# Two-layer conditioned transformer backbone with pooling, attention and squared-ReLU MLPs

A Trainium2 kernel in Tile, and a series of changes to it. Each change is traced through the code, then its result is given.

The kernel runs 512 latent and 256 context tokens through a pooling layer with an MLP and then an attention layer with an MLP, each modulated by vectors computed from `c` and `c_ctx`. MLP and attention weights arrive by DMA in `rawp` tiles, are split into high and low F32R halves, and meet on the Tensor engine as three products, with seven-product sums replacing eight in the inner MLP loops. Sums form in `psA` (two slots of two banks) and `psB` (four slots of one bank) and collect in `acc`, seen as `accv`. `Steps` sorts calls by time to set the order in which the code is traced; Tile derives the semaphores and slot waits from that order. Side work for later modulation is dealt out one `ada_step` at a time inside `mlp0`.

## The inputs

The reference program's inputs, by name, type and shape:

~~~text
x: float32 [1, 512, 1024]
c: float32 [1, 1024]
ctx: float32 [1, 256, 1024]
c_ctx: float32 [1024]
w_ada: float32 [2, 1024, 6144]
b_ada: float32 [2, 6144]
g_mix_pre: float32 [2, 1024]
g_mix_post: float32 [2, 1024]
g_mlp_pre: float32 [2, 1024]
g_mlp_post: float32 [2, 1024]
w_pool: float32 [1, 4, 256, 256]
pool_scale: float32 [1, 1024]
w_qkv: float32 [1, 1024, 1536]
g_q: float32 [1, 128]
g_k: float32 [1, 128]
w_o: float32 [1, 1024, 1024]
w_mlp_in: float32 [2, 1024, 4096]
w_mlp_out: float32 [2, 4096, 1024]
~~~

## The kernel

This version passes the check below. Parts that the changes do not touch are left out, as marked.

~~~python
from contextlib import ExitStack
import numpy as np
import concourse.bass as bass
from concourse import mybir
from concourse._compat import with_exitstack
from concourse.masks import make_identity
F32 = mybir.dt.float32
F32R = mybir.dt.float32r
BF16 = mybir.dt.bfloat16
AF = mybir.ActivationFunctionType
ALU = mybir.AluOpType
AX = mybir.AxisListType
PSUM = bass.MemoryType.PSUM
P = 128
D = 1024
KT = D // P
LAT = 512
CTX = 256
TOK = LAT + CTX
NL = LAT // P
NT = TOK // P
FF = 4096
NG = FF // 256
HD = 128
NQ = 8
NKV = 2
EPS = 1e-6
HALO = 8
BW = P + 2 * HALO
SEGS = ((0, LAT), (LAT, CTX))
SH1, SC1, GT1, SH2, SC2, GT2 = range(6)
TC_OPTS = dict(schedule_with_timeline_sim=True)
class Steps:
    def __init__(self):
        self.items = []
    def at(self, t, fn, *args):
        self.items.append((t, len(self.items), fn, args))
    def run(self):
        for _, _, fn, args in sorted(self.items, key=lambda z: z[:2]):
            fn(*args)
@with_exitstack
def backbone(ctx: ExitStack, tc, x, c, ctx_in, c_ctx, w_ada, b_ada, g_mix_pre, g_mix_post,
# ... lines 43 to 46 left out
    const = ctx.enter_context(tc.tile_pool(name="const", bufs=1))
    small = ctx.enter_context(tc.tile_pool(name="small", bufs=8))
    rawp = ctx.enter_context(tc.tile_pool(name="rawp", bufs=3, side="right"))
    tmp = ctx.enter_context(tc.tile_pool(name="tmp", bufs=3, side="right"))
    phase0 = ctx.enter_context(tc.tile_pool(name="phase0", bufs=1, side="right")).tile([P, 8], F32, name="phase0")
    held = [ExitStack(), ExitStack()]
    def residents(stack):
        pool = stack.enter_context(tc.tile_pool(name="residents", bufs=1, side="right"))
        return (pool.tile([P, NT, D], F32, name="xr"), pool.tile([P, 2, D], F32, name="gate"),
                pool.tile([P, D], BF16, name="junk"))
    xr, gate, junk = residents(held[0])
    psA = ctx.enter_context(tc.tile_pool(name="psA", bufs=2, space=PSUM))
    psB = ctx.enter_context(tc.tile_pool(name="psB", bufs=4, space=PSUM))
    spill = ctx.enter_context(tc.tile_pool(name="spill", bufs=1, space=bass.MemoryType.DRAM)).tile([P, NT, D], F32, name="spill")
    acc = const.tile([P, NT * D], F32, name="acc")
    ident = const.tile([P, P], F32, name="ident")
    cols = const.tile([P, 128], F32, name="cols")
    gpc = const.tile([P, 32], F32, name="gpc")
    cond = const.tile([P, KT, 32], F32, name="cond")
    sel = const.tile([P, 32], F32, name="sel")
    mods = [const.tile([P, 48, 2], F32, name=f"mods{i}") for i in range(2)]
    avec = [[const.tile([P, KT, 2], F32, name=f"avec{i}{s}") for s in range(2)] for i in range(2)]
    nhalf = const.tile([P, 4], F32, name="nhalf")
    grow = const.tile([P, 2, HD], F32, name="grow")
    ra = const.tile([P, 2 * KT * TOK], F32R, name="ra")
    rb = const.tile([P, 10240], F32R, name="rb")
    phase = ctx.enter_context(tc.tile_pool(name="phase", bufs=1)).tile([P, 40], F32, name="phase")
    eps = phase[:, 0:1]
    rawe = ExitStack()
    pools = [rawe.enter_context(tc.tile_pool(name="rawe", bufs=4))]
    unit, pinned = [rb[:, 6144:10240]], [True]
    def open_units():
        rawe.close()
        pools[0] = rawp
        units = ctx.enter_context(tc.tile_pool(name="units", bufs=1)).tile([P, 2 * 4096], F32R, name="units")
        unit.extend(units[:, 4096 * i: 4096 * (i + 1)] for i in range(2))
    hH = ra[:, 0:KT * TOK].rearrange("p (k n) -> p k n", n=TOK)
    hL = ra[:, KT * TOK:].rearrange("p (k n) -> p k n", n=TOK)
    accv = acc.rearrange("p (t n) -> p t n", n=D)
    def raw_load(src, width, pool=None):
        t = (pool or pools[0]).tile([P, 2048], F32, tag="raw", name="raw")
        d = sy.dma_start(t.rearrange("p (a b) -> p a b", b=width), src)
        if pinned[0]:
            tc.keep_in_program_order(d)
        return t
    def work_tile():
        return tmp.tile([P, D], F32, tag="t", name="work")
    def sm_tile(tag):
        return small.tile([P, 8], F32, tag=tag, name=tag, bufs=2 if tag == "gc" else 8)
    def split_halves(raw, hi, lo):
        for q in range(2):
            z = slice(1024 * q, 1024 * q + 1024)
            sc.copy(hi[:, z], raw[:, z])
            ve.tensor_tensor(out=lo[:, z], in0=raw[:, z], in1=hi[:, z], op=ALU.subtract)
    def split(raw, hi, lo, pin=False, pool_hi=False, pool_lo=False, q=None):
        if q is not None:
            raw, hi, lo = (z[:, 512 * q:512 * q + 512] for z in (raw, hi, lo))
        a = gp.tensor_copy(hi, raw) if pool_hi else sc.copy(hi, raw)
        if pin:
            tc.keep_in_program_order(a)
        b = (gp if pool_lo else ve).tensor_tensor(out=lo, in0=raw, in1=hi, op=ALU.subtract)
        if pin:
            tc.keep_in_program_order(b)
    HALVES, THIRDS = ((0, 512), (512, 512)), ((0, 512), (512, 256), (768, 256))
    class Ring:
        def __init__(self, slots, halves=False):
            self.slots, self.n, self.halves = slots, 0, halves
        def load(self, src, width, pin=False, wait=None):
            raw = raw_load(src, width, rawp)
            s = self.slots[self.n % len(self.slots)]
            self.n += 1
            hi, lo = s[:, 0:2048], s[:, 2048:4096]
            if wait is None and self.halves:
                split_halves(raw, hi, lo)
            elif wait is None:
                split(raw, hi, lo, pin)
            else:
                wait.append((raw, hi, lo))
            f = lambda a: a.rearrange("p (k n) -> p k n", n=width)
            return f(hi), f(lo)
    def mean_square(src, ss, n):
        sc.activation(junk[:, 0:src.shape[-1]], src, AF.Square, scale=float(D) ** -0.5, accum_out=ss[:, n:n + 1])
        sc.activation(ss[:, n + 4:n + 5], ss[:, n:n + 1], AF.Identity, bias=ss[:, n + 3:n + 4] if n else eps)
    def rstd(ss, parts):
        r = sm_tile("rs")
        gp.tensor_tensor(out=r[:, 0:1], in0=ss[:, parts + 3:parts + 4], in1=nhalf[:, 0:1], op=ALU.pow)
        return r
    def row_rstd(src):
        ss = sm_tile("ss")
        mean_square(src, ss, 0)
        return rstd(ss, 1)
    make_identity(nc, ident)
    onesr = const.tile([P, 2], F32R, name="onesr")
    ve.memset(nhalf, -0.5)
    ve.memset(eps, EPS)
    ve.memset(cond, 0.0)
    ve.tensor_scalar(out=onesr, in0=ident[:, 0:2], scalar1=0.0, scalar2=1.0, op0=ALU.mult, op1=ALU.add)
    sc.activation(sm_tile("sm")[:, 7:8], nhalf[:, 0:1], AF.Silu)
    pr1 = work_tile()[:, 0:P]
    pr2 = work_tile()[:, 0:P]
    ve.memset(pr2, 0.0)
    row = lambda a: a.rearrange("l (r p) -> (l r) p", p=P)
    xt = x.rearrange("b (t p) d -> p (b t) d", p=P)
    ct = ctx_in.rearrange("b (t p) d -> p (b t) d", p=P)
    xload = lambda t: sy.dma_start(xr[:, t, :], xt[:, t, :] if t < NL else ct[:, t - NL, :])
    xload(0)
    sy.dma_start(pr2[32:40, :], row(c))
    sy.dma_start(pr2[40:48, :], c_ctx.rearrange("(r p) -> r p", p=P))
    sy.dma_start(gate.rearrange("p a n -> p (a n)")[:, 8 * BW:12 * BW + 64], band[:, 0:4 * BW + 64])
    xload(1)
    sy.dma_start(pr2[0:16, :], row(g_mix_post))
    sy.dma_start(pr2[16:32, :], row(g_mlp_post))
    xload(2)
    sy.dma_start(pr1[0:96, :], row(b_ada))
    xload(3)
    sy.dma_start(pr1[96:112, :], row(g_mix_pre))
    sy.dma_start(pr1[112:128, :], row(g_mlp_pre))
    xload(4)
    xload(5)
    wsum = grow.rearrange("p a n -> p (a n)")[:, 0:16 * KT].rearrange("p (k n) -> p k n", k=KT)
    sy.dma_start(wsum, band[:, 4 * BW + 64:].rearrange("p (k n) -> p k n", k=KT))
    pp = psB.tile([P, 512], F32, tag="b", name="pp")
    te.transpose(pp[:, 128:256], pr2, ident)
    te.transpose(pp[:, 0:128], pr1, ident)
    ve.tensor_reduce(out=sel, in_=ident.rearrange("p (j c) -> p c j", c=32), axis=AX.X, op=ALU.add)
    sc.activation(cond[:, :, 0:2].rearrange("p k c -> p c k"),
                  pp[:, 160:176].rearrange("p (c k) -> p c k", k=KT), AF.Silu)
    ve.tensor_copy(cols, pp[:, 0:128])
    ve.tensor_copy(gpc, pp[:, 128:160])
    half_sel = mods[1].rearrange("p a c -> p (a c)")[:, 0:64].rearrange("p (h n) -> p h n", h=2)
    ve.memset(half_sel, 0.0)
    for h in range(2):
        ve.tensor_copy(half_sel[64 * h:64 * h + 64, h, :], sel[64 * h:64 * h + 64, :])
    parts, seeded, stale = {}, {}, [0]
    adaps = {}
    def ada_mm(i, m, c0, width, u):
        nk = 2048 // width
        raw = raw_load(w_ada[i, u * nk * P:(u + 1) * nk * P, m * D + c0:m * D + c0 + width]
                       .rearrange("(k p) n -> p k n", p=P), width).rearrange("p (k n) -> p k n", n=width)
        if u == 0:
            adaps[i, m, c0] = psB.tile([P, 512], F32, tag="b", name="psada")
        ps = adaps[i, m, c0]
        for kk in range(nk):
            k = u * nk + kk
            for h in range(width // 512):
                q = 32 * (h * nk + kk)
                te.matmul(ps[q:q + 32, :], cond[:, k, :], raw[:, kk, 512 * h:512 * h + 512],
                          start=(u == 0), stop=(k >= KT - nk), skip_group_check=True)
    def ada_sel(i, m, c0, width):
        ps = adaps.pop((i, m, c0))
        rows = work_tile()[:, 0:512]
        ve.transpose(rows, ps)
        v = rows.rearrange("p (b a x) -> p a x b", a=4, x=32)[:, :, 0:2, :]
        n, nb = width // 512, width // P
        for a in range(4):
            for h in range(n):
                te.matmul(ps[32 * a:32 * a + 32, 8 * h:8 * h + 8].rearrange("p (b c) -> p c b", c=2),
                          half_sel[:, h, :] if n == 2 else sel, v[:, a], start=True, stop=True)
        ada_out(i, m, c0 // 256, ps[:, 0:2 * nb], 2, nb)
    def ada_out(i, m, j, ps, nc_, w=2):
        at = m * KT + 2 * j
        ve.tensor_tensor(out=mods[i][:, at:at + w, 0:nc_], in0=ps.rearrange("p (b c) -> p b c", c=nc_),
                         in1=cols[:, i * 48 + at: i * 48 + at + w].unsqueeze(2).broadcast_to([P, w, nc_]),
                         op=ALU.add)
        if m in (SC1, SC2):
            s = 0 if m == SC1 else 1
            g0 = 96 + s * 16 + i * KT + 2 * j
            ve.scalar_tensor_tensor(out=avec[i][s][:, 2 * j:2 * j + w, 0:nc_], in0=mods[i][:, at:at + w, 0:nc_],
                                    scalar=1.0,
                                    in1=cols[:, g0:g0 + w].unsqueeze(2).broadcast_to([P, w, nc_]),
                                    op0=ALU.add, op1=ALU.mult)
    def ada_sum(i, m, j, nc_, part):
        raw = raw_load(w_ada[i, :, m * D + j * 256: m * D + (j + 1) * 256]
                       .rearrange("(k p) n -> p k n", p=P), 256).rearrange("p (k n) -> p k n", n=256)
        rows = []
        for c in range(nc_):
            r = small.tile([P, 256], F32, tag="rows", name="rows", bufs=3)
            z = ve.tensor_scalar(out=r, in0=raw[:, 0, :], scalar1=cond[:, 0, c:c + 1], scalar2=None, op0=ALU.mult)
            rows.append(r)
            tc.keep_in_program_order(z)
        for k in range(1, KT):
            for c, r in enumerate(rows):
                ve.scalar_tensor_tensor(out=r, in0=raw[:, k, :], scalar=cond[:, k, c:c + 1], in1=r,
                                        op0=ALU.mult, op1=ALU.add)
        for c, r in enumerate(rows):
            ve.transpose(raw[:, c, :], r)
        ve.tensor_reduce(out=part.rearrange("p (c g) -> p c g", c=nc_),
                         in_=raw[:, 0:nc_, :].rearrange("p c (g q) -> p c g q", q=32), axis=AX.X, op=ALU.add)
    def ada_fin(i, m, parts, nc_):
        n = 4 * nc_
        ps = psB.tile([P, 512], F32, tag="b", name="psada")
        stale[0] = 4
        for a in range(4):
            te.matmul(ps[32 * a:32 * a + 32, 0:2 * n], sel,
                      parts.rearrange("p (u c b a) -> p a u b c", c=nc_, b=2, a=4)[:, a], start=True, stop=True)
        ada_out(i, m, 0, ps[:, 0:2 * n], nc_, 8)
    def gate_cols(i, m, ci):
        gc = sm_tile("gc")
# ... lines 245 to 250 left out
    def gate_rows(i, m, ci):
        gc = gate_cols(i, m, ci)
        for h in range(2):
            ps = psB.tile([P, 512], F32, tag="b", name="psg")
# ... lines 255 to 258 left out
    def gate_diag(i, m, ci, to=None):
        to = ci if to is None else to
        gc = gate_cols(i, m, ci)
        gh = small.tile([P, 2, KT], F32R, tag="gh", name="gh", bufs=2)
        ve.tensor_copy(gh[:, 0, :], gc)
        ve.tensor_tensor(out=gh[:, 1, :], in0=gc, in1=gh[:, 0, :], op=ALU.subtract)
        dg = [tmp.tile([P, KT, P], F32R, tag="t", name="diag") for _ in range(2)]
        for z, d in enumerate(dg):
            ve.tensor_tensor(out=d, in0=ident.unsqueeze(1).broadcast_to([P, KT, P]),
                             in1=gh[:, z, :].unsqueeze(2).broadcast_to([P, KT, P]), op=ALU.mult)
        for h in range(2):
            ps = psB.tile([P, 512], F32, tag="b", name="psg")
            for z, d in enumerate(dg):
                te.matmul(ps, onesr[:, 0:1].broadcast_to([P, P]), d[:, 4 * h:4 * h + 4, :], start=(z == 0), stop=(z == 1))
            sc.copy(gate[:, to, 512 * h:512 * h + 512], ps)
    slot = [0] * NL + [1] * (NT - NL)
    def gated(t, dst, src, n0, n1, pool=False):
        return (gp if pool else ve).tensor_tensor(out=dst[:, n0:n1], in0=src, in1=gate[:, slot[t], n0:n1], op=ALU.mult)
    def residual(t, y, n0=0, n1=D):
        ve.scalar_tensor_tensor(out=xr[:, t, n0:n1], in0=y[:, n0:n1], scalar=rs[t][:, 0:1],
                                in1=xr[:, t, n0:n1], op0=ALU.mult, op1=ALU.add)
    def scaled(dst, t, r):
        ve.tensor_scalar(out=dst, in0=xr[:, t, :], scalar1=r[:, 0:1], scalar2=None, op0=ALU.mult)
    def modulated_pair(t, i, s, hi, lo, works, wide, fine, on_act):
# ... lines 283 to 290 left out
        for q in range(4):
            if not wide:
                ps = psB.tile([P, 2, 256], F32, tag="b", name="psx")
            elif q % 2 == 0:
                both = psA.tile([P, 4, 256], F32, tag="a", name="psx")
# ... lines 296 to 328 left out
    def mean_mm(k, q, narrow=False):
        g = k // 2
        if q == 0:
            if narrow:
                means[k] = [psB.tile([P, 512], F32, tag="b", name="psm") for _ in range(2)]
            else:
                both = psA.tile([P, 2, 512], F32, tag="a", name="psm")
# ... lines 336 to 354 left out
    def rows_a(t):
        rs[t] = row_rstd(xr[:, t, :])
    def rows_b(t):
        scaled(accv[:, t, :], t, rs[t])
# ... lines 359 to 382 left out
    def pool_weights():
        wraw = raw_load(w_pool[0].rearrange("g (k p) n -> p (g k) n", p=P), 256)
        pscale = rawp.tile([P, 2048], F32, tag="raw", name="pscale")[:, 0:D]
        sy.dma_start(pscale, pool_scale[0].partition_broadcast(P))
        pw.extend((wraw, pscale))
# ... lines 388 to 395 left out
    def pool_a(t):
        sl = slice(t * P, (t + 1) * P)
        pp_ = psA.tile([P, 2, 512], F32, tag="a", name="pspool")
# ... lines 399 to 405 left out
    def pool_ms(t):
        ss = sm_tile("ss")
        for q in range(2):
            mean_square(mix[t][:, q], ss, q)
        rs[t] = rstd(ss, 2)
    def pool_b(t):
        for q in range(2):
            gated(t, accv[:, t, :], mix[t][:, q], 512 * q, 512 * q + 512)
    def norm_r(t, half=False):
        y = yg.pop(t, accv[:, t, :])
        for h in range(2 if half else 1):
            residual(t, y, *((512 * h, 512 * h + 512) if half else (0, D)))
    def norm_s(t, half=False):
# ... lines 419 to 424 left out
        rs[t] = rstd(ss, 2)
    def norm_c(t, act, pool):
        r = rs[t][:, 0:1]
        if act:
# ... lines 429 to 433 left out
    def turn_c(t, act):
        if t // 2 not in turned:
            turned[t // 2] = rawp.tile([P, 2048], F32, tag="raw", name="turn")
# ... lines 437 to 443 left out
    def turn_pair(q, on_act):
        src = turned.pop(q)
        for kk in range(4):
            ps = psB.tile([P, 2, 256], F32, tag="b", name="psx")
# ... lines 448 to 464 left out
    def norm_pair(t, i, s, hi, lo, wide, fine, on_act):
        modulated_pair(t, i, s, hi, lo, [accv[:, t, :], accv[:, t + 1, :]], wide, fine, on_act)
    def chunks0(g):
        return [[(0, 0, 0, 384), (1, 0, 384, 384)]], [(0, 2, 384, 0)]
    def chunks1(g):
        if g == 0:
            return [[(0, 0, 0, 256)], [(1, 0, 256, 256)]], [(0, 2, 256, 0)]
        return [[(0, 0, 0, 512)]], [(0, 1, 512, 0)]
    CHUNKS = {TOK: chunks0, LAT: chunks1}
    hids0 = [(rb[:, 3072 * b:3072 * b + 1536], rb[:, 3072 * b + 1536:3072 * b + 3072]) for b in range(2)]
    class Inner:
        def __init__(self, g, w, aH, aL, hid, chunks_of, ntok):
            self.w, self.a, self.ntok = w, (aH, aL), ntok
            self.hid = hid and [z.rearrange("p (f n) -> p f n", n=ntok) for z in hid]
            self.chunks, self.pieces = chunks_of(g)
            self.ps = {}
        def part(self, c, f, ks=range(KT)):
            (wH, wL), (aH, aL) = self.w, self.a
            if f not in self.ps:
                self.ps[f] = psA.tile([P, 2, 512], F32, tag="a", name="psin")
# ... lines 485 to 490 left out
        def relu(self, f):
            r = work_tile()[:, 0:self.ntok]
            for b0, nb, ln, t0 in self.pieces:
                sc.activation(r[:, t0:t0 + nb * ln].rearrange("p (b n) -> p b n", n=ln),
                              self.ps[f][:, b0:b0 + nb, 0:ln], AF.Relu)
            return r
        def square(self, f):
            hi, lo = self.hid
            r = self.relu(f)
            sc.activation(r, r, AF.Square)
            sc.copy(hi[:, f, :], r)
            ve.tensor_tensor(out=lo[:, f, :], in0=r, in1=hi[:, f, :], op=ALU.subtract)
# ... lines 503 to 511 left out
    HN = TOK // 2
    quad = lambda z, u, h: [z[:, 4 * u + k, HN * h:HN * h + HN] for k in range(4)]
    A11, A12, A21, A22 = ((quad(hH, u, h), quad(hL, u, h)) for h in range(2) for u in range(2))
    S = {}
    def sums():
        for t in (1, 2, 0, 3, 4, 5):
            tc.keep_in_program_order(sy.dma_start(spill[:, t], xr[:, t]))
        held[0].close()
        S["held"] = ExitStack()
        pool = S["held"].enter_context(tc.tile_pool(name="sums", bufs=1, side="right"))
        f, parts[0] = pool.tile([P, 8520], F32R, name="sums"), pool.tile([P, 192], F32, name="parts")
        u = unit[0]
        n4 = 4 * HN
        at = {1: (f[:, 0:n4], f[:, n4:2 * n4]), 2: (f[:, 2 * n4:3 * n4], f[:, 3 * n4:4 * n4]),
              4: (u[:, 0:n4], u[:, n4:2 * n4])}
        k4 = lambda z: [z[:, HN * k:HN * k + HN] for k in range(z.shape[-1] // HN)]
        for n, (hi, lo) in at.items():
            S[n] = k4(hi), k4(lo)
        h3, l3 = f[:, 4 * n4:5 * n4], [u[:, 2 * n4:2 * n4 + 2 * HN], f[:, 5 * n4:5 * n4 + 2 * HN]]
        S[3] = k4(h3), [z for x in l3 for z in k4(x)]
        src = acc.rearrange("p (q u k h n) -> p u h k q n", u=2, k=4, h=2, n=P)
        def put(n, j, a, b, op):
            hs = slice(2 * HN * j, 2 * HN * j + 2 * HN)
            wide = lambda z: z.rearrange("p (k q n) -> p k q n", k=2, n=P)
            w = work_tile()[:, 0:2 * HN]
            for m in range(2):
                ve.tensor_tensor(out=wide(w)[:, m], in0=a[:, m], in1=b[:, m], op=op)
            hi, lo = (h3[:, hs], l3[j]) if n == 3 else (z[:, hs] for z in at[n])
            sc.copy(hi, w)
            ve.tensor_tensor(out=lo, in0=w, in1=hi, op=ALU.subtract)
            return wide(w)
        for j in range(2):
            a11, a21, a12, a22 = (src[:, u, h, 2 * j:2 * j + 2] for u in range(2) for h in range(2))
            w1 = put(1, j, a21, a22, ALU.add)
            w2 = put(2, j, w1, a11, ALU.subtract)
            put(4, j, a12, w2, ALU.subtract)
            put(3, j, a11, a21, ALU.subtract)
# ... lines 549 to 553 left out
        def put(reg, src, n):
            hi, lo = reg[:, 0:n], reg[:, n:2 * n]
            sc.copy(k4(hi), src)
            ve.tensor_tensor(out=k4(lo), in0=src, in1=k4(hi), op=ALU.subtract)
            ops = lambda z: [[z[:, 512 * m + P * k:512 * m + P * k + P] for k in range(4)] for m in range(n // 512)]
            return list(zip(ops(hi), ops(lo)))
# ... lines 560 to 568 left out
        def put3(m0, nm, src):
            hi, lo = (z[:, 0:4, HN + P * m0:HN + P * (m0 + nm)].rearrange("p k (m n) -> p m k n", n=P) for z in (hH, hL))
            sc.copy(hi, src)
            ve.tensor_tensor(out=lo, in0=src, in1=hi, op=ALU.subtract)
            return [tuple([z[:, m, k] for k in range(4)] for z in (hi, lo)) for m in range(nm)]
# ... lines 574 to 576 left out
    class Seven:
        def __init__(self, products, hid):
            self.products = products
            self.a, self.ntok = (hH, hL), TOK
            self.hid = [z.rearrange("p (f n) -> p f n", n=TOK) for z in hid]
# ... lines 582 to 587 left out
        def run(self, between=None):
            px, py = (psA.tile([P, 2, 512], F32, tag="a", name="psin") for _ in range(2))
# ... lines 590 to 609 left out
            for f, r in enumerate((r0, r1)):
                sc.activation(r, r, AF.Square)
                sc.copy(hi[:, f, :], r)
                ve.tensor_tensor(out=lo[:, f, :], in0=r, in1=hi[:, f, :], op=ALU.subtract)
    def w_in(i, g, rg, pin=False, wait=None):
        return rg.load(w_mlp_in[i, :, g * 256:(g + 1) * 256].rearrange("(k p) n -> p k n", p=P), 256, pin, wait)
    def w_out(i, g, rg, pin=False):
        return rg.load(w_mlp_out[i, g * 256:(g + 1) * 256, :].rearrange("(k p) n -> p k n", p=P), D, pin)
    st = Steps()
    for t in range(NT):
        st.at([2.965, 5.5, 6.559, 8.059, 9.559, 12.094][t], rows_a, t)
        st.at([5.159, 8.462, 12.185, 11.882, 11.6, 13.1][t], rows_b, t)
    def ada_units(m, c0, width, times, fin):
        for u, t in enumerate(times):
            st.at(t, ada_mm, 0, m, c0, width, u)
        st.at(fin, ada_sel, 0, m, c0, width)
# ... lines 626 to 643 left out
    raws = []
    st.at(58.95, lambda: first.append(Inner(0, w_in(0, 0, ring, False, raws), hH, hL, hids0[0], chunks0, TOK)))
    for q in range(4):
        st.at(61 + q, lambda q: split(*raws[0], False, False, False, q), q)
    st.at(66.95, open_units)
    order = (1, 2, 0, 3, 4, 5)
    for n, t in enumerate(order):
        p = [31.5, 34.7, 47.3, 50.4, 53.5, 56.6][n]
        y = [43.5, 44.5, 51.5, 54.6, 57.7, 60.8][n]
# ... lines 653 to 664 left out
            st.at(z + .1, lambda k, f: first[0].part(0, f, (k,)), k, f)
    st.run()
    pso = {}
    def out_mm(i, parts, t, cols=HALVES):
        at_ = place_of[t] if i == 0 else t
        ts_ = slice(at_ * P, (at_ + 1) * P)
        seeded[t] = i == 0 and parts[0][0] > 0 and len(parts) == 1 and t in (1, 4) and stale[0] <= 0
        stale[0] -= 2
        pss = [psB.tile([P, 512], F32, tag="b", name="pso") for _ in cols]
        if seeded[t]:
            for (c0, w), ps in zip(cols, pss):
                sc.copy(ps, accv[:, t, c0:c0 + w])
        seq = [(a, f, w) for (_, (hi, lo), (wH, wL)) in parts for f in range(2)
               for a, w in ((hi, wH), (hi, wL), (lo, wH))]
        order = [(n, h) for n in range(len(seq)) for h in range(len(cols))]
        if len(parts) > 1:
            order.sort(key=lambda z: (z[0] >= (9 if cols == HALVES else 0), z[1]))
        for n, h in order:
            a, f, w = seq[n]
            te.matmul(pss[h][:, 0:cols[h][1]], a[:, f, ts_], w[:, f, cols[h][0]:sum(cols[h])],
                      start=(n == 0 and not seeded[t]), stop=(n == len(seq) - 1), skip_group_check=seeded[t])
        pso[t] = pss
    def out_ev(i, parts, t, cols=HALVES):
        for (c0, w), ps in zip(cols, pso[t]):
            d = accv[:, t, c0:c0 + w]
            if parts[0][0] == 0:
                sc.copy(d, ps)
            elif seeded[t]:
                sc.copy(d, ps)
            else:
                ve.tensor_tensor(out=d, in0=d, in1=ps[:, 0:w], op=ALU.add)
    def finish(i, parts, order, last, also=()):
        st = Steps()
        for z in also:
            st.at(*z)
        for n, t in enumerate(order):
            cols = THIRDS if (i, t) == (1, NL - 1) else HALVES
            st.at(5.2 * n, out_mm, i, parts, t, cols)
            st.at(5.2 * n + 5.2, out_ev, i, parts, t, cols)
            last(st, n, t)
        st.run()
    def mlp0(inner, hids, order, extra, mid, last, before_last):
        aH, aL = inner.a
        one = lambda z: Ring([z], True)
        wi = w_in(0, 1, one(unit[1]))
        for f in range(2):
            inner.square(f)
        wo_ = w_out(0, 0, one(unit[2]))
        sums()
        for g in range(NG - 1):
            if g:
                wo_, products = w_out(0, g, one(unit[2])), weights_sums(g + 1)
            part = (g, inner.hid, wo_)
            extra(g)
            if g:
                inner = Seven(products, hids[(g + 1) % len(hids)])
            else:
                inner = Inner(g + 1, wi, aH, aL, hids[(g + 1) % len(hids)], chunks0, TOK)
            inner.run((lambda: mid(g)) if g < NG - 2 else None)
            if g == NG - 2:
                wo_ = w_out(0, NG - 1, one(unit[1]))
            else:
                for t in range(NT):
                    out_mm(0, [part], t)
                    out_ev(0, [part], t)
        before_last()
        finish(0, [part, (NG - 1, inner.hid, wo_)], order, last)
    def mlp1(inner, last):
        nonlocal xr, gate, junk
        for t in range(NL):
            sy.dma_start(spill[:, t], xr[:, t])
        held[1].close()
        closing = ExitStack()
        pool = closing.enter_context(tc.tile_pool(name="pairs", bufs=1, side="right"))
        ops = pool.tile([P, 5 * 1024], F32R, name="pairs")
        F = pool.tile([P, 2, 2, LAT], F32, name="hid")
        m7 = pool.tile([P, 2, 512], F32, name="m7")
        pool.tile([P, 8], F32, name="phase1")
        h2 = lambda z: z.rearrange("p (f n) -> p f n", f=2)
        X = [(h2(ops[:, 1024 * n:1024 * n + 512]), h2(ops[:, 1024 * n + 512:1024 * n + 1024])) for n in range(5)]
        home = [ra[:, 4096:6144], ra[:, 6144:8192], unit[1][:, 0:2048], unit[1][:, 2048:4096],
                unit[2][:, 0:2048], unit[2][:, 2048:4096], rb[:, 4096:6144]]
        W = [(h2(z[:, 0:1024]), h2(z[:, 1024:2048])) for z in home]
        ins = [Ring([rb[:, 0:4096]]), Ring([ra[:, 0:4096]])]
        M = [accv[:, 4:6, 0:512], accv[:, 2:4, 512:1024], accv[:, 0:2, 0:512], accv[:, 2:4, 0:512],
             m7, accv[:, 4:6, 512:1024], accv[:, 0:2, 512:1024]]
        operand = [0, 1, 2, 3, 4, 0, 1]
        def put(slot_, src, pin=False):
            hi, lo = slot_
            for z in (sc.copy(hi, src), ve.tensor_tensor(out=lo, in0=src, in1=hi, op=ALU.subtract)):
                if pin:
                    tc.keep_in_program_order(z)
        def both(n, a, b, op, pin=False):
            w = h2(work_tile()[:, 0:n])
            z = ve.tensor_tensor(out=w, in0=a, in1=b, op=op)
            if pin:
                tc.keep_in_program_order(z)
            return w
        def rows_of(g):
            r = raw_load(w_mlp_out[1, g * 256:(g + 1) * 256, :].rearrange("(k p) n -> p k n", p=P), D)
            r = h2(r)
            return r[:, :, 0:512], r[:, :, 512:1024]
        def squares(inner, q):
            for f in range(2):
                inner.part(len(inner.chunks) - 1, f)
                sc.activation(F[:, q, f, :], inner.relu(f), AF.Square)
            return F[:, q, :, 0:256], F[:, q, :, 256:512]
        def product(n, first_):
            (aH, aL), (wH, wL) = X[operand[n]], W[n]
            for t in range(2):
                ps = psB.tile([P, 512], F32, tag="b", name="pso")
# ... lines 776 to 782 left out
        def inner_of(g, hid=None):
            return Inner(g, wi[g % 2], h1H, h1L, hid, chunks1, LAT)
# ... lines 785 to 822 left out
        for q in range(2):
# ... lines 824 to 826 left out
            for f in range(2):
                put((hi[:, f], lo[:, f]), raw[:, f])
            wo_.append((hi, lo))
        m1, m7_, m2, m4, m5, m6, m3 = M
        add = lambda d, a, b, op=ALU.add: ve.tensor_tensor(out=d, in0=a, in1=b, op=op)
# ... lines 832 to 843 left out
        closing.close()
        xr, gate, junk = residents(ctx)
        for t in range(NL):
            sy.dma_start(xr[:, t], spill[:, t])
        finish(1, [(NG - 2 + q, last_[q].hid, wo_[q]) for q in range(2)], range(NL), last, ((5.1, gate_diag, 1, GT2, 0),))
    dual = [(0, GT2, 2), (1, SC1, 2), (1, SH1, 2)]
    lone = [(1, m, 1) for m in (GT1, SC2, SH2)]
    work, due = [], []
    for n in range(12):
        work.append((*dual[n // 4], n % 4, 64 * (n // 4 % 2)))
        work.append((*lone[n // 4], n % 4, 128 + 32 * (n // 4 % 2)))
    def ada_step():
        for u in [u for u in due if u[0] <= 0]:
            ada_fin(*u[1:])
        due[:] = [(u[0] - 1, *u[1:]) for u in due if u[0] > 0]
        if work:
            i, m, nc_, j, at = work.pop(0)
            ada_sum(i, m, j, nc_, parts[0][:, at + 8 * nc_ * j:at + 8 * nc_ * j + 8 * nc_])
            if j == 3:
                due.append((2, i, m, parts[0][:, at:at + 32 * nc_], nc_))
    def mid0(g):
        if g:
            ada_step()
    def head_gains():
        sy.dma_start(grow[:, 0, :], g_q[0].partition_broadcast(P))
        sy.dma_start(grow[:, 1, :], g_k[0].partition_broadcast(P))
        ve.tensor_scalar(out=grow[:, 0, :], in0=grow[:, 0, :], scalar1=float(HD) ** -0.5, scalar2=None, op0=ALU.mult)
    def extra0(g):
        if g == 1:
            pinned[0] = False
        if g == 4:
            head_gains()
        if g:
            ada_step()
        if g == 2:
            tc.keep_in_program_order(sc.activation(sm_tile("sm")[:, 7:8], nhalf[:, 0:1], AF.Exp))
    kTH = rb[:, 0:1536].rearrange("p (h n) -> p h n", n=TOK)
    kTL = rb[:, 1536:3072].rearrange("p (h n) -> p h n", n=TOK)
    vH = rb[:, 3072:4608].rearrange("p (t n) -> p t n", n=256)
    vL = rb[:, 4608:6144].rearrange("p (t n) -> p t n", n=256)
    q32 = acc[:, 0:NL * D].rearrange("p (t n) -> p t n", n=D)
    tabs = acc[:, 4 * D:6 * D].rearrange("p (w s t n) -> p w s t n", w=2, s=2, t=NL)
    swap = lambda a, o: a.rearrange("p (h o d) -> p h o d", o=2, d=32)[:, :, o, :]
    def rope_load():
        ropes = rope.rearrange("s (t p) n -> p s t n", p=P)
        for w in range(2):
            for s in range(2):
                sy.dma_start(tabs[:, w, s], ropes[:, s])
    def rope_tables():
        for w in (1, 0):
# ... lines 894 to 901 left out
    def project(t, ws):
        ps = psB.tile([P, 512], F32, tag="b", name="psq")
        sl = slice(t * P, (t + 1) * P)
        for k in range(KT):
            wH, wL = ws[k // 4]
            for n, (a, w) in enumerate(((hH, wH), (hH, wL), (hL, wH))):
                te.matmul(ps, a[:, k, sl], w[:, k % 4, :], start=(k == 0 and n == 0),
                          stop=(k == KT - 1 and n == 2))
        return ps
    def head_rstd(ps, nh):
        ss, ms, r = sm_tile("ss"), sm_tile("ms"), sm_tile("rs")
        for h in range(nh):
            sc.activation(junk[:, 0:HD], ps[:, h * HD:(h + 1) * HD], AF.Square, accum_out=ss[:, h:h + 1])
        gp.tensor_scalar(out=ms[:, 0:nh], in0=ss[:, 0:nh], scalar1=1.0 / HD, scalar2=EPS, op0=ALU.mult, op1=ALU.add)
        gp.tensor_tensor(out=r[:, 0:nh], in0=ms[:, 0:nh], in1=nhalf[:, 0:nh], op=ALU.pow)
        return r
    def head_norm(ps, r, nh, w, t, out_):
        n = nh * HD
        kn = work_tile()
        a = kn[:, 0:n]
        ve.tensor_tensor(out=b3(a), in0=b3(ps[:, 0:n]), in1=r[:, 0:nh].unsqueeze(2).broadcast_to([P, nh, HD]),
# ... lines 923 to 936 left out
    chunks, qring, raw0 = {}, [], []
    def w_chunk(ch, kk, wait=None, pin=False):
        chunks.setdefault(ch, []).append(
            qring[0].load(w_qkv[0, 512 * kk:512 * kk + 512, 512 * ch:512 * ch + 512]
                      .rearrange("(k p) n -> p k n", p=P), 512, pin, wait))
    pj = {}
    def norm_a(t, cols=HALVES):
        ss = sm_tile("ss")
        for n, (c0, w) in enumerate(cols):
            mean_square(accv[:, t, c0:c0 + w], ss, n)
        rs[t] = rstd(ss, len(cols))
    def norm_g(t, pool=False, cols=HALVES):
        yg[t] = work_tile()
        for c0, w in cols:
            z = gated(t, yg[t], accv[:, t, c0:c0 + w], c0, c0 + w, pool)
            if cols == THIRDS:
                tc.keep_in_program_order(z)
    def kv_a(t):
        pj[t] = project(t, chunks[2])
    def kv_e(t):
        ps = pj[t]
        sc.copy(vH[:, t, :], ps[:, 256:512])
        ve.tensor_tensor(out=vL[:, t, :], in0=ps[:, 256:512], in1=vH[:, t, :], op=ALU.subtract)
        pj[t] = ps, head_rstd(ps, NKV)
    def kv_b(t):
        ps, r = pj[t]
        kf = xr[:, 4, 256 * (t % 4):256 * (t % 4) + 256]
        head_norm(ps, r, NKV, 1, t, kf)
        pj[t] = kf
    def kv_c(t):
        kf = pj[t]
        pk = psB.tile([P, 512], F32, tag="b", name="pk")
        for h in range(NKV):
            te.transpose(pk[:, h * P:(h + 1) * P], kf[:, h * HD:(h + 1) * HD], ident)
        pk3 = pk[:, 0:256].rearrange("p (h n) -> p h n", n=P)
        sl = slice(t * P, (t + 1) * P)
        sc.copy(kTH[:, :, sl], pk3)
        ve.tensor_tensor(out=kTL[:, :, sl], in0=pk3, in1=kTH[:, :, sl], op=ALU.subtract)
    def q_a(ch, t):
        pj[ch, t] = project(t, chunks[ch])
    def q_e(ch, t):
        ps = pj[ch, t]
        pj[ch, t] = ps, head_rstd(ps, 4)
    def q_b(ch, t):
        ps, r = pj[ch, t]
        head_norm(ps, r, 4, 0, t, q32[:, t, 512 * ch:512 * ch + 512])
# ... lines 983 to 1017 left out
            st.at(83, w_chunk, 1, 1, raws)
            st.at(83.01, lambda: split(*raws[4], True, False, False))
            attention(st, 102.5, 2.7)
            output(st, 102.5 + 2.7 * 43.691)
    def before0():
        nonlocal xr, gate, junk
        S["held"].close()
        xr, gate, junk = residents(held[1])
        gate_diag(0, GT2, 0)
        gate_diag(0, GT2, 1)
        for t in (4, 5, 0, 1, 2, 3):
            sy.dma_start(xr[:, t], spill[:, t])
        qring.append(Ring([unit[0], unit[2], unit[1]]))
        w_chunk(2, 0, raw0)
    oH = ra[:, 0:4096].rearrange("p (h n) -> p h n", n=LAT)
    oL = ra[:, 4096:8192].rearrange("p (h n) -> p h n", n=LAT)
    qTs = [(z[:, 0:512], z[:, 512:1024]) for z in (unit[0][:, 0:1024], unit[0][:, 1024:2048],
                                                    unit[1][:, 3072:4096], unit[2][:, 3072:4096])]
    qbuf = lambda h: qTs[h if h < 2 else 2 + h % 2]
    pTH = unit[2][:, 0:NT * LAT].rearrange("p (s n) -> p s n", n=LAT)
    pTL = unit[1][:, 0:NT * LAT].rearrange("p (s n) -> p s n", n=LAT)
    pbuf = lambda i: (xr[:, 4, 0:TOK], xr[:, 5, 0:TOK], gate[:, 1, 0:TOK], acc[:, 4 * D:4 * D + TOK])[i]
    aring = Ring([ra[:, 8192:12288], unit[0], unit[1], unit[2]])
    def wo_unit(ch, kk, wait=None):
        return aring.load(w_o[0, 512 * kk:512 * kk + 512, 512 * ch:512 * ch + 512]
                          .rearrange("(k p) n -> p k n", p=P), 512, True, wait)
    steps = [(h, t) for h in range(NQ) for t in range(NL)]
    smx = {}
    def q_head(h):
        qH, qL = qbuf(h)
        pq = psB.tile([P, 512], F32, tag="b", name="pq")
        for t in range(NL):
            te.transpose(pq[:, t * P:(t + 1) * P], q32[:, t, h * HD:(h + 1) * HD], ident)
        sc.copy(qH, pq)
        ve.tensor_tensor(out=qL, in0=pq, in1=qH, op=ALU.subtract)
    def s_scores(i):
# ... lines 1054 to 1056 left out
        ps = psA.tile([P, 2, 512], F32, tag="a", name="pss")
        sl = slice(t * P, (t + 1) * P)
        for n, (a, b) in enumerate(((qH, kTH), (qH, kTL), (qL, kTH))):
            for c2 in range(2):
                te.matmul(ps[:, c2, 0:384], a[:, sl], b[:, kv, 384 * c2:384 * c2 + 384],
                          start=(n == 0), stop=(n == 2))
        v = ps[:, :, 0:384]
# ... lines 1064 to 1075 left out
    def s_turn(i):
# ... lines 1077 to 1079 left out
        for b in range(2):
            ps = psB.tile([P, 3, P], F32, tag="b", name="pspt")
# ... lines 1082 to 1087 left out
    def s_values(i):
# ... lines 1089 to 1093 left out
        po = psB.tile([P, 512], F32, tag="b", name="po")
# ... lines 1095 to 1106 left out
    def attn_cols(ch, t):
        if (ch, t) == (1, NL - 1):
            return THIRDS[1:]
        return ((512 * ch, 512),)
    def attn_mm(ch, t):
        sl = slice(t * P, (t + 1) * P)
        ps1[t] = []
        for c0, width in attn_cols(ch, t):
            ps = psB.tile([P, 512], F32, tag="b", name="psy")[:, 0:width]
# ... lines 1116 to 1157 left out
    def output(st, base):
        at = lambda i, fn, *args: st.at(base + i, fn, *args)
        for n, (ch, t) in enumerate(((0, 0), (0, 1), (1, 0), (0, 2), (1, 1), (0, 3), (1, 2), (1, 3))):
            b = 5.2 * n
            at(b, attn_mm, ch, t)
            at([5.2, 10.4, 15.6, 20.8, 26, 31.2, 36.4, 41.6][n], attn_ev, ch, t)
            if ch:
                at([16.9, 27.3, 37.7, 42.9][t], norm_r, t, (False, False, False, False)[t])
                at([17.9, 28.3, 38.7, 43.9][t], norm_s, t, (False, False, False, False)[t])
                at([18.814, 29.214, 39.614, 46.4][t], norm_c, t, (False, True, True, False)[t], (False, True, True, False)[t])
                if t % 2:
                    at(36.3 if t == 1 else 47.4, norm_pair, t - 1, 1, 1, h1H, h1L, t == 1, t == 3,
                       ((False, True, True, False, True, False, True, False), (True, False, True, False, True, False, True, False))[t // 2])
        for f in range(2):
            at((41, 42)[f], lambda *a: first1[0].part(*a), 0, f)
        parts[1] = small.tile([P, 32], F32, tag="part", name="part", bufs=1)
        for j in range(4):
            at((7, 12, 17, 25)[j], ada_sum, 1, GT2, j, 1, parts[1][:, 8 * j:8 * j + 8])
        raws = []
        at(20, lambda: first1.append(Inner(0, w_in(1, 0, early, False, raws), h1H, h1L, None, chunks1, LAT)))
        at(32, lambda: split(*raws[0], False, True, False))
    def fin_b(t):
        y = yg.pop(t)
        for n0, n1 in ((0, 512), (512, D)):
            residual(t, y, n0, n1)
            sy.dma_start(out[0, t * P:(t + 1) * P, n0:n1], xr[:, t, n0:n1])
    def last1(st, n, t):
        cols = THIRDS if t == NL - 1 else HALVES
        st.at(5.2 * n + 5.3, norm_a, t, cols)
        st.at(5.2 * n + 5.4, norm_g, t, False, cols)
        st.at(5.2 * n + 7.8, fin_b, t)
    mlp0(first[0], hids0, (4, 5, 0, 1, 2, 3), extra0, mid0, last0, before0)
    mlp1(first1[0], last1)
_INS = ["x", "c", "ctx", "c_ctx", "w_ada", "b_ada", "g_mix_pre", "g_mix_post", "g_mlp_pre", "g_mlp_post",
# ... lines 1192 to 1223 left out
def kernel(**inputs):
# ... lines 1225 to 1231 left out
    args = [nc.dram_tensor(n, a.shape, mybir.dt.from_np(a.dtype), kind="ExternalInput").ap()
            for n, a in arrays.items()]
    res = nc.dram_tensor("out_0", (1, LAT, D), F32, kind="ExternalOutput").ap()
# ... lines 1235 to 1239 left out
~~~

## The check

Each version is built for the chip and then run in the instruction-level simulator with its race detector on. The run must end, and the outputs must be finite and agree with the reference within bounds. A version can fail by a data race (a PSUM bank conflict among them), a semaphore race, a deadlock, NaN or inf, wrong values, a read of memory that it has not written, or a refusal by the build. The simulator fills memory that was never written with NaN and refuses most reads of bytes that still belong to an earlier tile. Tile gives a tile its slot at its first write; tiles of one tag take their slots in the order in which the code first writes them, while other ready work may be reordered; a deadlock over slots is found when the kernel is built.

## Change 1, to the kernel above

~~~diff
--- before.py
+++ after.py
@@ -688,7 +688,7 @@
         for (c0, w), ps in zip(cols, pso[t]):
             d = accv[:, t, c0:c0 + w]
             if parts[0][0] == 0:
-                sc.copy(d, ps)
+                ve.tensor_copy(d, ps)
             elif seeded[t]:
                 sc.copy(d, ps)
             else:
@@ -876,7 +876,7 @@
         if g:
             ada_step()
         if g == 2:
-            tc.keep_in_program_order(sc.activation(sm_tile("sm")[:, 7:8], nhalf[:, 0:1], AF.Exp))
+            sc.activation(sm_tile("sm")[:, 7:8], nhalf[:, 0:1], AF.Exp)
     kTH = rb[:, 0:1536].rearrange("p (h n) -> p h n", n=TOK)
     kTL = rb[:, 1536:3072].rearrange("p (h n) -> p h n", n=TOK)
     vH = rb[:, 3072:4608].rearrange("p (t n) -> p t n", n=256)
~~~

The change moves the first group's evacuation in `out_ev` from `sc.copy` to `ve.tensor_copy` and drops the program-order pin on the `AF.Exp` activation in `extra0`. Two things are to be checked: whether the copies into `accv` stay ordered after the reads of `acc` in `sums` and before later accumulation, and whether the `Exp` activation may be placed anywhere without disturbing an `sm` slot or a pinned instruction.

`parts[0][0] == 0` holds only in `mlp0` at `g` = 0; both `finish` calls pass 14 there. Six `t` times two `HALVES` make 12 copies, each from a whole `[P, 512]` fp32 bank into 512 columns of `accv`. `accv` is a view of `acc`, which `sums` reads through `src`, and `sums()` is traced before the loop. Tile tracks that tile, so each copy waits for those reads and for its bank's last matmul. The later `out=d, in0=d` additions and the seeding `sc.copy` wait for the copy. None of this depends on the copying engine, and the Vector engine may take one tensor input from PSUM.

The `Exp` call reads only `nhalf`, written once by `ve.memset(nhalf, -0.5)`, and writes column 7 of its own new `sm` tile, one of 8 slots, which nothing printed reads. It is ready early and holds no slot for a reader. The Trainium skill's ScalarE page says the back end puts a table load before every activation that needs one, so placement changes only the table loads, not the values. Dropping the pin removes one constraint; the other pinned instructions keep theirs.

Verdict: it passes the check.

Result: the version passed the check.

## Change 2, to the kernel above

This one passes the check and is taken as given; some later changes start from it.

~~~diff
--- before.py
+++ after.py
@@ -93,11 +93,13 @@
         return tmp.tile([P, D], F32, tag="t", name="work")
     def sm_tile(tag):
         return small.tile([P, 8], F32, tag=tag, name=tag, bufs=2 if tag == "gc" else 8)
-    def split_halves(raw, hi, lo):
+    def split_halves(raw, hi, lo, pin=False):
         for q in range(2):
             z = slice(1024 * q, 1024 * q + 1024)
-            sc.copy(hi[:, z], raw[:, z])
-            ve.tensor_tensor(out=lo[:, z], in0=raw[:, z], in1=hi[:, z], op=ALU.subtract)
+            for a in (sc.copy(hi[:, z], raw[:, z]),
+                      ve.tensor_tensor(out=lo[:, z], in0=raw[:, z], in1=hi[:, z], op=ALU.subtract)):
+                if pin:
+                    tc.keep_in_program_order(a)
     def split(raw, hi, lo, pin=False, pool_hi=False, pool_lo=False, q=None):
         if q is not None:
             raw, hi, lo = (z[:, 512 * q:512 * q + 512] for z in (raw, hi, lo))
@@ -117,7 +119,7 @@
             self.n += 1
             hi, lo = s[:, 0:2048], s[:, 2048:4096]
             if wait is None and self.halves:
-                split_halves(raw, hi, lo)
+                split_halves(raw, hi, lo, pin)
             elif wait is None:
                 split(raw, hi, lo, pin)
             else:
@@ -668,12 +670,12 @@
     def out_mm(i, parts, t, cols=HALVES):
         at_ = place_of[t] if i == 0 else t
         ts_ = slice(at_ * P, (at_ + 1) * P)
-        seeded[t] = i == 0 and parts[0][0] > 0 and len(parts) == 1 and t in (1, 4) and stale[0] <= 0
+        seeded[t] = len(parts) > 1 or (i == 0 and parts[0][0] > 0 and t in (1, 4) and stale[0] <= 0)
         stale[0] -= 2
         pss = [psB.tile([P, 512], F32, tag="b", name="pso") for _ in cols]
         if seeded[t]:
             for (c0, w), ps in zip(cols, pss):
-                sc.copy(ps, accv[:, t, c0:c0 + w])
+                sc.copy(ps[:, 0:w], accv[:, t, c0:c0 + w])
         seq = [(a, f, w) for (_, (hi, lo), (wH, wL)) in parts for f in range(2)
                for a, w in ((hi, wH), (hi, wL), (lo, wH))]
         order = [(n, h) for n in range(len(seq)) for h in range(len(cols))]
@@ -685,6 +687,8 @@
                       start=(n == 0 and not seeded[t]), stop=(n == len(seq) - 1), skip_group_check=seeded[t])
         pso[t] = pss
     def out_ev(i, parts, t, cols=HALVES):
+        if len(parts) > 1:
+            return
         for (c0, w), ps in zip(cols, pso[t]):
             d = accv[:, t, c0:c0 + w]
             if parts[0][0] == 0:
@@ -706,10 +710,10 @@
     def mlp0(inner, hids, order, extra, mid, last, before_last):
         aH, aL = inner.a
         one = lambda z: Ring([z], True)
-        wi = w_in(0, 1, one(unit[1]))
+        wi = w_in(0, 1, one(unit[1]), True)
         for f in range(2):
             inner.square(f)
-        wo_ = w_out(0, 0, one(unit[2]))
+        wo_ = w_out(0, 0, one(unit[2]), True)
         sums()
         for g in range(NG - 1):
             if g:
@@ -862,7 +866,7 @@
             if j == 3:
                 due.append((2, i, m, parts[0][:, at:at + 32 * nc_], nc_))
     def mid0(g):
-        if g:
+        if g > 1:
             ada_step()
     def head_gains():
         sy.dma_start(grow[:, 0, :], g_q[0].partition_broadcast(P))
@@ -873,7 +877,7 @@
             pinned[0] = False
         if g == 4:
             head_gains()
-        if g:
+        if g > 1:
             ada_step()
         if g == 2:
             tc.keep_in_program_order(sc.activation(sm_tile("sm")[:, 7:8], nhalf[:, 0:1], AF.Exp))
@@ -942,15 +946,13 @@
     pj = {}
     def norm_a(t, cols=HALVES):
         ss = sm_tile("ss")
-        for n, (c0, w) in enumerate(cols):
-            mean_square(accv[:, t, c0:c0 + w], ss, n)
+        for n, ((c0, w), ps) in enumerate(zip(cols, pso[t])):
+            mean_square(ps[:, 0:w], ss, n)
         rs[t] = rstd(ss, len(cols))
     def norm_g(t, pool=False, cols=HALVES):
         yg[t] = work_tile()
-        for c0, w in cols:
-            z = gated(t, yg[t], accv[:, t, c0:c0 + w], c0, c0 + w, pool)
-            if cols == THIRDS:
-                tc.keep_in_program_order(z)
+        for (c0, w), ps in zip(cols, pso[t]):
+            gated(t, yg[t], ps[:, 0:w], c0, c0 + w, pool)
     def kv_a(t):
         pj[t] = project(t, chunks[2])
     def kv_e(t):
@@ -1021,6 +1023,8 @@
             output(st, 102.5 + 2.7 * 43.691)
     def before0():
         nonlocal xr, gate, junk
+        for u in due:
+            ada_fin(*u[1:])
         S["held"].close()
         xr, gate, junk = residents(held[1])
         gate_diag(0, GT2, 0)
~~~

## Change 3, on top of change 2

~~~diff
--- before.py
+++ after.py
@@ -670,12 +670,12 @@
     def out_mm(i, parts, t, cols=HALVES):
         at_ = place_of[t] if i == 0 else t
         ts_ = slice(at_ * P, (at_ + 1) * P)
-        seeded[t] = len(parts) > 1 or (i == 0 and parts[0][0] > 0 and t in (1, 4) and stale[0] <= 0)
+        seeded[t] = i == 0 and parts[0][0] > 0 and len(parts) == 1 and t in (1, 4) and stale[0] <= 0
         stale[0] -= 2
         pss = [psB.tile([P, 512], F32, tag="b", name="pso") for _ in cols]
         if seeded[t]:
             for (c0, w), ps in zip(cols, pss):
-                sc.copy(ps[:, 0:w], accv[:, t, c0:c0 + w])
+                sc.copy(ps, accv[:, t, c0:c0 + w])
         seq = [(a, f, w) for (_, (hi, lo), (wH, wL)) in parts for f in range(2)
                for a, w in ((hi, wH), (hi, wL), (lo, wH))]
         order = [(n, h) for n in range(len(seq)) for h in range(len(cols))]
@@ -687,8 +687,6 @@
                       start=(n == 0 and not seeded[t]), stop=(n == len(seq) - 1), skip_group_check=seeded[t])
         pso[t] = pss
     def out_ev(i, parts, t, cols=HALVES):
-        if len(parts) > 1:
-            return
         for (c0, w), ps in zip(cols, pso[t]):
             d = accv[:, t, c0:c0 + w]
             if parts[0][0] == 0:
@@ -946,13 +944,15 @@
     pj = {}
     def norm_a(t, cols=HALVES):
         ss = sm_tile("ss")
-        for n, ((c0, w), ps) in enumerate(zip(cols, pso[t])):
-            mean_square(ps[:, 0:w], ss, n)
+        for n, (c0, w) in enumerate(cols):
+            mean_square(accv[:, t, c0:c0 + w], ss, n)
         rs[t] = rstd(ss, len(cols))
     def norm_g(t, pool=False, cols=HALVES):
         yg[t] = work_tile()
-        for (c0, w), ps in zip(cols, pso[t]):
-            gated(t, yg[t], ps[:, 0:w], c0, c0 + w, pool)
+        for c0, w in cols:
+            z = gated(t, yg[t], accv[:, t, c0:c0 + w], c0, c0 + w, pool)
+            if cols == THIRDS:
+                tc.keep_in_program_order(z)
     def kv_a(t):
         pj[t] = project(t, chunks[2])
     def kv_e(t):
~~~

The change returns the last two groups to unseeded sums added into `accv`, which `norm_a` and `norm_g` read again, keeping the later `ada_step` start and the flush. Two things are to be checked: whether `out_ev` completes each `accv` slice before `norm_a` and `norm_g` read it, and whether `stale` still keeps seeded `out_mm` calls off banks that `ada_fin` wrote only in part.

`finish` sets `out_mm` at 5.2n and `out_ev` at 5.2n + 5.2; `last1` sets `norm_a` at 5.2n + 5.3 and `norm_g` at 5.2n + 5.4. With two `parts`, `seeded[t]` is false, the matmul with `n == 0` starts each bank, and `out_ev` adds pieces of 512 + 512 or 512 + 256 + 256 columns, all 1024, into `accv`. Tile orders the two readers after those additions. For layer 0, `last0` is untouched, and `out_mm`, `out_ev`, `norm_a` and `norm_g` are again word for word those of the kernel above, which passes with that `last0`.

`ada_step` now runs 13 times from `extra0` and 12 from `mid0`. An entry of `due` fires three calls after it is made, so `ada_fin` runs in calls 10, 11, 18 and 19: `mid0(6)`, `extra0(7)`, `mid0(10)`, `extra0(11)`. Each comes before its group's six `out_mm` calls. `stale[0]` is 4 at `t` = 0, 2 at `t` = 1 and -4 at `t` = 4, so only `t` = 4 is seeded, after eight full-width started tiles on four slots. The flush in `before0` fires the last two, and no call after it is seeded.

Verdict: it passes the check.

Result: the version passed the check.

## Change 4, on top of change 3

~~~diff
--- before.py
+++ after.py
@@ -670,12 +670,12 @@
     def out_mm(i, parts, t, cols=HALVES):
         at_ = place_of[t] if i == 0 else t
         ts_ = slice(at_ * P, (at_ + 1) * P)
-        seeded[t] = i == 0 and parts[0][0] > 0 and len(parts) == 1 and t in (1, 4) and stale[0] <= 0
+        seeded[t] = len(parts) > 1 or (i == 0 and parts[0][0] > 0 and t in (1, 4) and stale[0] <= 0)
         stale[0] -= 2
         pss = [psB.tile([P, 512], F32, tag="b", name="pso") for _ in cols]
         if seeded[t]:
             for (c0, w), ps in zip(cols, pss):
-                sc.copy(ps, accv[:, t, c0:c0 + w])
+                sc.copy(ps[:, 0:w], accv[:, t, c0:c0 + w])
         seq = [(a, f, w) for (_, (hi, lo), (wH, wL)) in parts for f in range(2)
                for a, w in ((hi, wH), (hi, wL), (lo, wH))]
         order = [(n, h) for n in range(len(seq)) for h in range(len(cols))]
@@ -687,6 +687,8 @@
                       start=(n == 0 and not seeded[t]), stop=(n == len(seq) - 1), skip_group_check=seeded[t])
         pso[t] = pss
     def out_ev(i, parts, t, cols=HALVES):
+        if len(parts) > 1:
+            return
         for (c0, w), ps in zip(cols, pso[t]):
             d = accv[:, t, c0:c0 + w]
             if parts[0][0] == 0:
@@ -1023,8 +1025,6 @@
             output(st, 102.5 + 2.7 * 43.691)
     def before0():
         nonlocal xr, gate, junk
-        for u in due:
-            ada_fin(*u[1:])
         S["held"].close()
         xr, gate, junk = residents(held[1])
         gate_diag(0, GT2, 0)
~~~

The change seeds the last two groups' sums in PSUM again, makes `out_ev` return early for them, and removes the flush of `due` from `before0`. Two things are to be checked: whether `accv` holds the complete sums when `norm_a` and `norm_g` read it, and whether every entry of `due` has reached `ada_fin` by the last `ada_step`, so that all of `mods[1]` read later is written.

`finish(1, ...)` passes groups 14 and 15, so `len(parts)` is 2. `out_mm` copies `accv` into the banks and accumulates both groups there; `out_ev` then returns at once. `norm_a` runs `mean_square(accv[:, t, c0:c0 + w], ss, n)` and `norm_g` multiplies `accv[:, t, c0:c0 + w]`. No printed line moves `pso[t]` anywhere, so both read sums that lack groups 14 and 15. `fin_b` adds that `y` to `xr` and stores it to `out`, for all four `t`. Nothing is unwritten, so the numbers are finite and wrong.

There is a second fault. `ada_step` runs 13 times from `extra0` and 12 from `mid0`, 25 in all. The last two entries of `due` are made in calls 23 and 24 and would fire in calls 26 and 27. `ada_fin` for `(1, SH1)` and `(1, SH2)` therefore never runs. Chunks 0 to 7 and 24 to 31 of `mods[1]` keep the zeros and ones of `half_sel`, which again are finite. The missing groups stand first because they reach `out` directly, whatever the modulation holds. Output 0 disagrees with the reference.

Verdict: it gives wrong values.

Result: the version gave wrong values.

~~~text
output 0 (1, 512, 1024): relative error 5.106e-01 (under 2e-2 is asked for); farthest at (0, 231, 287): -2.202639102935791 for 8.456375122070312
~~~

## Change 5, to the kernel above

~~~diff
--- before.py
+++ after.py
@@ -200,8 +200,9 @@
         n, nb = width // 512, width // P
         for a in range(4):
             for h in range(n):
+                z = slice(P // n * h, P // n * (h + 1))
                 te.matmul(ps[32 * a:32 * a + 32, 8 * h:8 * h + 8].rearrange("p (b c) -> p c b", c=2),
-                          half_sel[:, h, :] if n == 2 else sel, v[:, a], start=True, stop=True)
+                          sel[z], v[z, a], start=True, stop=True)
         ada_out(i, m, c0 // 256, ps[:, 0:2 * nb], 2, nb)
     def ada_out(i, m, j, ps, nc_, w=2):
         at = m * KT + 2 * j
~~~

The change replaces `half_sel` in `ada_sel` by matmuls that contract only a partition slice of `sel` and `v`, 64 partitions each when `n` is 2. Two things are to be checked: whether each slice holds exactly the rows that `half_sel` selected for that `h`, and whether matmuls from partitions 0 and 64 can write the same bank and quadrant of `ps` without conflict.

`half_sel` is zeroed, then `half_sel[64 * h:64 * h + 64, h, :]` takes the same rows of `sel`. With `n` = 2, `z` is partitions 0 to 63 for `h` = 0 and 64 to 127 for `h` = 1. The partitions left out of each contraction were multiplied by zero before, so the slices hold the right rows and the sums are unchanged. With `n` = 1, `z` is all 128 partitions.

For `a` = 0 both matmuls write `ps[0:32, ...]`: `h` = 0 columns 0 to 7, `h` = 1 columns 8 to 15, one bank and one quadrant. The full `half_sel` used all 128 rows of the array, so the pair shared one row tile. Now the stationary operands start at partitions 0 and 64 and occupy two different row tiles in one 64x32 tiling. They are traced one after the other on the Tensor engine, and no line puts a wait between them. The Trainium skill's PSUM page says that different row tiles cannot access one bank at the same time, that software must order them, and that two such writes into one bank and quadrant raise a collision at 4 or more fp32 columns. Each writes 8, so the two writes to `psada` race.

Verdict: it fails with a data race.

Result: the version failed with a data race.

~~~text
PsumBankConflict: PSUM bank conflict (core 0): PE WRITE(psada_338) and the earlier PE WRITE(psada_338) both use PSUM bank 7, partitions 0-31, and nothing orders them: the earlier instruction is PE instruction #139 and engine PE is only synchronized with PE instructions through #138. PSUM collision: two Tensor Engine matmuls from different row tiles (stationary operands at SBUF partitions 0 and 64, tiling mode 64x32) write the same PSUM bank quadrant (partitions 0-31 and 0-31) without ordering. The PE array runs different row tiles of one tiling mode concurrently; on trn2 this is NRT error 1004 (PSUM_COLLISION) at 4 or more fp32 columns per matmul and silently wrong sums at 1-2 columns. Order the two with a semaphore wait, or put them on different banks. (neuron-cc's scheduler fences such pairs, in a pass concourse does not run; Tile serializes the accesses to each PSUM bank.)
[cut]
~~~

## Change 6, on top of change 2

This one passes the check and is taken as given; later changes start from it.

~~~diff
--- before.py
+++ after.py
@@ -159,11 +159,12 @@
     sy.dma_start(pr2[0:16, :], row(g_mix_post))
     sy.dma_start(pr2[16:32, :], row(g_mlp_post))
     xload(2)
+    sy.dma_start(gate.rearrange("p a n -> p (a n)")[:, 8 * BW:12 * BW + 64], band[:, 0:4 * BW + 64])
+    xload(3)
     sy.dma_start(pr1[0:96, :], row(b_ada))
-    xload(3)
     sy.dma_start(pr1[96:112, :], row(g_mix_pre))
+    xload(4)
     sy.dma_start(pr1[112:128, :], row(g_mlp_pre))
-    xload(4)
     xload(5)
     wsum = grow.rearrange("p a n -> p (a n)")[:, 0:16 * KT].rearrange("p (k n) -> p k n", k=KT)
     sy.dma_start(wsum, band[:, 4 * BW + 64:].rearrange("p (k n) -> p k n", k=KT))
@@ -175,10 +176,6 @@
                   pp[:, 160:176].rearrange("p (c k) -> p c k", k=KT), AF.Silu)
     ve.tensor_copy(cols, pp[:, 0:128])
     ve.tensor_copy(gpc, pp[:, 128:160])
-    half_sel = mods[1].rearrange("p a c -> p (a c)")[:, 0:64].rearrange("p (h n) -> p h n", h=2)
-    ve.memset(half_sel, 0.0)
-    for h in range(2):
-        ve.tensor_copy(half_sel[64 * h:64 * h + 64, h, :], sel[64 * h:64 * h + 64, :])
     parts, seeded, stale = {}, {}, [0]
     adaps = {}
     def ada_mm(i, m, c0, width, u):
@@ -186,25 +183,24 @@
         raw = raw_load(w_ada[i, u * nk * P:(u + 1) * nk * P, m * D + c0:m * D + c0 + width]
                        .rearrange("(k p) n -> p k n", p=P), width).rearrange("p (k n) -> p k n", n=width)
         if u == 0:
-            adaps[i, m, c0] = psB.tile([P, 512], F32, tag="b", name="psada")
-        ps = adaps[i, m, c0]
+            adaps[i, m, c0] = [psB.tile([P, 512], F32, tag="b", name="psada") for _ in range(width // 512)]
         for kk in range(nk):
             k = u * nk + kk
-            for h in range(width // 512):
-                q = 32 * (h * nk + kk)
+            q = 32 * (k % 4)
+            for h, ps in enumerate(adaps[i, m, c0]):
                 te.matmul(ps[q:q + 32, :], cond[:, k, :], raw[:, kk, 512 * h:512 * h + 512],
-                          start=(u == 0), stop=(k >= KT - nk), skip_group_check=True)
+                          start=(k < 4), stop=(k >= 4), skip_group_check=True)
     def ada_sel(i, m, c0, width):
-        ps = adaps.pop((i, m, c0))
-        rows = work_tile()[:, 0:512]
-        ve.transpose(rows, ps)
+        pss = adaps.pop((i, m, c0))
+        rows = work_tile()[:, 0:width]
+        for h, ps in enumerate(pss):
+            ve.transpose(rows[:, 512 * h:512 * h + 512], ps)
+        nb = width // P
         v = rows.rearrange("p (b a x) -> p a x b", a=4, x=32)[:, :, 0:2, :]
-        n, nb = width // 512, width // P
         for a in range(4):
-            for h in range(n):
-                te.matmul(ps[32 * a:32 * a + 32, 8 * h:8 * h + 8].rearrange("p (b c) -> p c b", c=2),
-                          half_sel[:, h, :] if n == 2 else sel, v[:, a], start=True, stop=True)
-        ada_out(i, m, c0 // 256, ps[:, 0:2 * nb], 2, nb)
+            te.matmul(pss[0][32 * a:32 * a + 32, 0:2 * nb].rearrange("p (b c) -> p c b", c=2), sel, v[:, a],
+                      start=True, stop=True)
+        ada_out(i, m, c0 // 256, pss[0][:, 0:2 * nb], 2, nb)
     def ada_out(i, m, j, ps, nc_, w=2):
         at = m * KT + 2 * j
         ve.tensor_tensor(out=mods[i][:, at:at + w, 0:nc_], in0=ps.rearrange("p (b c) -> p b c", c=nc_),
~~~

## Change 7, on top of change 6

~~~diff
--- before.py
+++ after.py
@@ -159,12 +159,11 @@
     sy.dma_start(pr2[0:16, :], row(g_mix_post))
     sy.dma_start(pr2[16:32, :], row(g_mlp_post))
     xload(2)
-    sy.dma_start(gate.rearrange("p a n -> p (a n)")[:, 8 * BW:12 * BW + 64], band[:, 0:4 * BW + 64])
+    sy.dma_start(pr1[0:96, :], row(b_ada))
     xload(3)
-    sy.dma_start(pr1[0:96, :], row(b_ada))
     sy.dma_start(pr1[96:112, :], row(g_mix_pre))
+    sy.dma_start(pr1[112:128, :], row(g_mlp_pre))
     xload(4)
-    sy.dma_start(pr1[112:128, :], row(g_mlp_pre))
     xload(5)
     wsum = grow.rearrange("p a n -> p (a n)")[:, 0:16 * KT].rearrange("p (k n) -> p k n", k=KT)
     sy.dma_start(wsum, band[:, 4 * BW + 64:].rearrange("p (k n) -> p k n", k=KT))
@@ -666,12 +665,12 @@
     def out_mm(i, parts, t, cols=HALVES):
         at_ = place_of[t] if i == 0 else t
         ts_ = slice(at_ * P, (at_ + 1) * P)
-        seeded[t] = len(parts) > 1 or (i == 0 and parts[0][0] > 0 and t in (1, 4) and stale[0] <= 0)
+        seeded[t] = i == 0 and parts[0][0] > 0 and len(parts) == 1 and t in (1, 4) and stale[0] <= 0
         stale[0] -= 2
         pss = [psB.tile([P, 512], F32, tag="b", name="pso") for _ in cols]
         if seeded[t]:
             for (c0, w), ps in zip(cols, pss):
-                sc.copy(ps[:, 0:w], accv[:, t, c0:c0 + w])
+                sc.copy(ps, accv[:, t, c0:c0 + w])
         seq = [(a, f, w) for (_, (hi, lo), (wH, wL)) in parts for f in range(2)
                for a, w in ((hi, wH), (hi, wL), (lo, wH))]
         order = [(n, h) for n in range(len(seq)) for h in range(len(cols))]
@@ -683,8 +682,6 @@
                       start=(n == 0 and not seeded[t]), stop=(n == len(seq) - 1), skip_group_check=seeded[t])
         pso[t] = pss
     def out_ev(i, parts, t, cols=HALVES):
-        if len(parts) > 1:
-            return
         for (c0, w), ps in zip(cols, pso[t]):
             d = accv[:, t, c0:c0 + w]
             if parts[0][0] == 0:
@@ -942,13 +939,15 @@
     pj = {}
     def norm_a(t, cols=HALVES):
         ss = sm_tile("ss")
-        for n, ((c0, w), ps) in enumerate(zip(cols, pso[t])):
-            mean_square(ps[:, 0:w], ss, n)
+        for n, (c0, w) in enumerate(cols):
+            mean_square(accv[:, t, c0:c0 + w], ss, n)
         rs[t] = rstd(ss, len(cols))
     def norm_g(t, pool=False, cols=HALVES):
         yg[t] = work_tile()
-        for (c0, w), ps in zip(cols, pso[t]):
-            gated(t, yg[t], ps[:, 0:w], c0, c0 + w, pool)
+        for c0, w in cols:
+            z = gated(t, yg[t], accv[:, t, c0:c0 + w], c0, c0 + w, pool)
+            if cols == THIRDS:
+                tc.keep_in_program_order(z)
     def kv_a(t):
         pj[t] = project(t, chunks[2])
     def kv_e(t):
~~~

The change removes one of two `band` loads into `gate`, reorders start loads, and returns the last two groups to unseeded sums added into and read from `accv`. Two things are to be checked: whether the remaining load fills the `band` region of `gate` before its first reader, and whether `out_ev` finishes each `accv` slice before `norm_a` and `norm_g` read it.

The load that remains stands before `xload(1)` and writes flat columns 1152 to 1791 of `gate` from `band[:, 0:4 * BW + 64]`, 640 columns. The removed line named the same destination and source, so it only wrote the same values again. Between the allocation of `gate` and the remaining load no line touches that tile, so every reader is traced after it and Tile makes it wait for the DMA. `pr1` still receives rows 0:96, 96:112 and 112:128 before its transpose, and all six `xload` calls stay.

With two `parts` no call is seeded: `n == 0` starts each bank, and `out_ev` adds all 1024 columns into `accv` at 5.2n + 5.2. `last1` places `norm_a` at 5.2n + 5.3 and `norm_g` at 5.2n + 5.4, so Tile orders their reads after the additions. For layer 0 the four functions match the kernel above word for word, and `last0` is untouched. Seeding remains for `t` in (1, 4) of single groups, after the 12 full-width started tiles of `g` = 0, and `stale[0] = 4` still bars `t` = 1 after an `ada_fin`.

Verdict: it passes the check.

Result: the version passed the check.
